# A change to a kernel

A Trainium2 kernel in raw Bass. Each change is traced through the code before it is run; then its result is given, and at the end why.

## The inputs

From the reference program:

~~~python
D_MODEL = 1024
BATCH = 1
SEQ = 256
DEPTH = 2
MIX_WIDTH = D_MODEL
CONV_CH = MIX_WIDTH // 2
CONV_GROUPS = 8
CONV_K = 31
DIFF_WIDTH = MIX_WIDTH - CONV_CH
HEAD_DIM = 64
N_DIFF_HEADS = DIFF_WIDTH // (2 * HEAD_DIM)
D_FF = 2816
NUM_BUCKETS = 32
MAX_DISTANCE = 128
BLOCK_Q = 128
EPS = 1e-6
IN_COLS = 2 * CONV_CH + 3 * DIFF_WIDTH
CHUNK = 64
N_MIXERS = 2
N_A_LAYERS = (DEPTH + 1) // 2
N_B_LAYERS = DEPTH // 2
RET_HEADS = 4
RET_QK_DIM = D_MODEL // RET_HEADS
RET_V_DIM = 2 * RET_QK_DIM
RET_V_WIDTH = RET_HEADS * RET_V_DIM
RET_IN_WIDTH = 2 * D_MODEL + 2 * RET_V_WIDTH
ROPE_BASE = 10000.0
SGU_BLOCK = 128
SGU_GROUPS = 8
SGU_FFN = 6 * D_MODEL
SGU_HALF = SGU_FFN // 2
SGU_GROUP_DIM = SGU_HALF // SGU_GROUPS
PEER_HEADS = 8
PEER_NKEYS = 128
PEER_EXPERTS = PEER_NKEYS * PEER_NKEYS
PEER_KEY_DIM = 256
PEER_HALF = PEER_KEY_DIM // 2
PEER_TOPK = 16
PEER_TOKEN_BLOCK = 128
_drawn_inputs = setup_inputs
def setup_inputs(seed=0):
    out = dict(first_inputs(seed))
    for name, value in second_inputs(seed + 1).items():
        if name != "x":
            out[name + "_2"] = value
    return out
def setup_inputs(seed=0):
    import zlib
    import numpy as np
    out = dict(_drawn_inputs(seed))
    spreads = {}
    factors = {'ffn1_norm': 3.404,
     'conv_norm': 10.678,
     'q_norm': 4.033,
     'k_norm': 4.764,
     'subln_norm': 3.705,
     'ffn2_norm': 4.675,
     'norm_mix_2': 2.771,
     'norm_ffn_2': 23.808,
     'sgu_b_in_2': 8.0,
     'sgu_ln_g_2': 27.723,
     'sgu_ln_b_2': 64.0,
     'sgu_b_s_2': 11.794}
    for name, (base, spread) in spreads.items():
        noise = np.random.default_rng([zlib.crc32(name.encode()), seed]).standard_normal(out[name].shape)
        drawn = base * np.exp(spread * noise) if base else spread * noise
        out[name] = __import__('jax').numpy.asarray(drawn.astype(out[name].dtype))
    for name, factor in factors.items():
        out[name] = (out[name] * factor).astype(out[name].dtype)
    return out
~~~

## The kernel

This version passes the check below. Parts that the changes do not touch are left out, as marked.

~~~python
import math
import numpy as np
import concourse.bass as bass
from concourse import mybir
from contextlib import ExitStack
FP = mybir.dt.float32
FR = mybir.dt.float32r
HF = mybir.dt.float16
U32 = mybir.dt.uint32
I32 = mybir.dt.int32
ALU = mybir.AluOpType
ACT = mybir.ActivationFunctionType
X = mybir.AxisListType.X
T = 256
D = 1024
KT = 8
# ... lines 17 to 42 left out
class Queue:
    def __init__(self, sem):
        self.sem, self.count, self.items, self.seen = sem, 0, [], {}
    def wait(self, *tokens):
        for t in tokens:
# ... lines 48 to 53 left out
            if self.seen.get(id(sem), 0) < value:
                self.seen[id(sem)] = value
                self.items.append(lambda e, sem=sem, value=value: e.wait_ge(sem, value))
    def do(self, fn, after=(), mark=True):
        self.wait(*after)
        if not mark:
            self.items.append(fn)
            return None
        self.count += 1
        self.items.append(lambda e: fn(e).then_inc(self.sem, 1))
        return (self.sem, self.count)
    def dma(self, dst, src, sem, value, after=()):
        self.wait(*after)
        self.items.append(lambda e: e.dma_start(dst, src).then_inc(sem, 16))
# ... lines 68 to 71 left out
class Slots:
# ... lines 73 to 77 left out
    def free(self, i, *tokens):
        self.tokens[i] = list(tokens)
def build(nc, a, out):
    ctx = ExitStack()
    with ctx:
        def sb(name, shape, dt=FP):
            return ctx.enter_context(nc.sbuf_tensor(name, shape, dt))[:]
# ... lines 85 to 87 left out
        x = sb("x", [128, KT, T])
        hh_ = sb("h_hi", [128, KT, T], FR)
        hl_ = sb("h_lo", [128, KT, T], FR)
        sq = sb("sq", [128, 2, T])
        tmp_h = sb("tmp_h", [128, 3, T])
        ident = sb("ident", [128, 128])
        ones = sb("ones", [128, 128])
        half1 = sb("half1", [128, 128])
        iota = sb("iota", [128, 128], HF)
        iota16 = sb("iota16", [128, 16], HF)
# ... lines 98 to 103 stand in the diff
        subg = sb("subg", [128, L])
        raw_t = sb("raw", [128, NRAW, 2 * UNIT])
        whi = sb("w_hi", [128, NPAIR, UNIT], FR)
        wlo = sb("w_lo", [128, NPAIR, UNIT], FR)
        NA = 29000
        arena_at = (nc.sbuf_base + 31) // 32 * 32
        sb("arena", [128, NA])
        def place(at, *shape, dt=FP):
            n = int(np.prod(shape))
            assert at % 8 == 0 and at + (n if dt is not HF else (n + 1) // 2) <= NA
            v = nc.alloc_sbuf_tensor_at(f"at{at}_{nc.next_id()}", [128, n], dt, offset=arena_at + 4 * at)[:]
            if len(shape) > 1:
                names = "abcd"[:len(shape)]
                v = v.rearrange(f"p ({' '.join(names)}) -> p {' '.join(names)}",
                                **{k: s for k, s in zip(names[1:], shape[1:])})
            return v
        psum = [ctx.enter_context(nc.psum_tensor(f"ps{i}", [128, 512], FP))[:] for i in range(8)]
        scratch = nc.dram_tensor("bias_rows", (4, 384), FP, kind="Internal").ap()
        def col(name, l=0):
            c, n = COLS[(name, l)]
            return cols[:, c:c + n]
        A_BIAS = NA - 4 * 384
        class Carve:
            def __init__(self):
                self.at = 0
            def __call__(self, *shape, dt=FP):
                v = place(self.at, *shape, dt=dt)
                n = int(np.prod(shape))
                self.at += (n if dt is not HF else (n + 1) // 2) + 7 & ~7
                return v
        order = []
        def add(src, n, lo="v", n0=0):
            for i in range(n0, n0 + n):
                order.append((src[i], lo))
        for l in range(L):
# ... lines 139 to 142 left out
            add(a["w_out"][l], 4)
# ... lines 144 to 178 left out
        class Stream:
# ... lines 180 to 183 left out
            def split(self):
                src, lo = order[self.chunk]
                raw = raw_t[:, self.chunk % NRAW, self.half * UNIT:(self.half + 1) * UNIT]
                if isinstance(lo, tuple):
                    n = 2 * lo[1] + self.half
                    c = mod[:, n // 48, n % 48:n % 48 + 1]
                    t = dve.do(lambda e: e.tensor_tensor_reduce(raw, raw, crow, 1.0, 0.0, ALU.mult, ALU.add, c),
                               after=[t_raw[self.chunk], t_crow])
                    self.t_ada = t
                else:
                    i = self.n_split % NPAIR
                    self.n_split += 1
                    hi, low = whi[:, i, :], wlo[:, i, :]
                    t = act.do(lambda e: e.activation(hi, raw, ACT.Copy), after=[t_raw[self.chunk], *self.pair_free[i]])
                    eng = dve if lo == "v" else pool
                    t = eng.do(lambda e: e.tensor_tensor(low, raw, hi.bitcast(FP), ALU.subtract), after=[t, *self.pair_free[i]])
                    self.ready.append((hi, low, t, i, src))
                self.half += 1
                if self.half == 2:
                    fetch(self.chunk + NRAW, [t])
                    self.half = 0
                    self.chunk += 1
# ... lines 206 to 212 left out
            def free(self, i, tok):
                self.pair_free[i] = [tok]
        stream = Stream()
        class Blocks:
            def __init__(self, src, n=0):
                self.src, self.n, self.k = src, 2 * n, BLK
            def take(self):
                if self.k == BLK:
                    self.hi, self.lo, self.tok, self.slot = stream.next(self.src[self.n // 2])
                    self.n += 1
                    self.k = 0
                c = slice(self.k * 128, (self.k + 1) * 128)
                self.k += 1
                return self.hi[:, c], self.lo[:, c], self.tok
            def used(self, tok):
                if self.k == BLK:
                    stream.free(self.slot, tok)
            def last(self):
                return self.k == BLK
        banks = Slots(psum[0:6])
        sum_bank = psum[7]
        conv_bank = psum[6]
        def mm(o, lhs, rhs, start, stop, after=(), mark=False, loose=False):
            return pe.do(lambda e: e.matmul(o, lhs, rhs, start=start, stop=stop, **({"skip_group_check": True} if loose else {})),
                         after=after, mark=mark)
        def mm3(o, lhs, rhs, start, stop, after=(), mark=False, loose=False):
# ... lines 239 to 241 left out
        def project(blocks, o, rhs, rhs_toks, after=()):
            n = len(rhs)
            for k in range(n):
                hi, lo, tok = blocks.take()
                last = k == n - 1 or blocks.last()
# ... lines 247 to 249 left out
        def project_rows(src, n, cols_done, t_h):
            vb = [banks.take() for _ in range(2)]
            for u in range(4):
                hi, lo, tok, slot = stream.next(src[2 * n + u // 2])
                for tt in range(2):
# ... lines 255 to 260 left out
                    if u == 3:
                        banks.free(vb[tt][0], cols_done(tt, vb[tt][1], t))
                stream.free(slot, t)
        def split(hi, lo, src, after, after_hi=()):
            t = act.do(lambda e: e.activation(hi, src, ACT.Copy), after=[*after, *after_hi])
            return dve.do(lambda e: e.tensor_tensor(lo, src, hi.bitcast(FP), ALU.subtract), after=[t])
        hk = [(hh_[:, k, :], hl_[:, k, :]) for k in range(KT)]
        s_c = [sem(f"s_c{i}") for i in range(8)]
        t_x = act.dma(x, a["x"], s_c[0], 16)
        t_cols = act.dma(cols, a["cols"], s_c[1], 16)
        t_id = act.dma(ident, a["ident"], s_c[2], 16)
        t_half = act.dma(half1, a["half1"], s_c[3], 16)
        iof = tmp_h[:, 0, 0:144]
        crow = place(A_BIAS - D, D)
        t_cr = act.dma(crow, a["c_2"].partition_broadcast(128), sem("s_cr"), 16)
        t_iof = act.dma(iof, a["iota"], s_c[4], 16)
        t_ones = dve.do(lambda e: e.memset(ones, 1.0))
        dve.do(lambda e: e.memset(epsc[:, 0:1], EPS), mark=False)
        t_eps = dve.do(lambda e: e.memset(epsc[:, 1:2], 0.0))
        t_io = dve.do(lambda e: e.tensor_copy(iota, iof[:, 0:128]), after=[t_iof])
        t_io = dve.do(lambda e: e.tensor_copy(iota16, iof[:, 128:144]))
        act.wait(t_cols, t_x, t_eps)
        dve.wait(t_cols, t_x, t_eps)
        pe.wait(t_ones, t_id, t_half, t_x)
        pool.wait(t_cols)
        t_lams = [None]
        def lambdas():
            t = dve.do(lambda e: e.tensor_tensor(lam[:, 0:4], col("lam_q"), col("lam_k"), ALU.mult))
            bi, b, fr = banks.take()
            t = mm(b[:, 0:4], ones, lam[:, 0:4], True, True, after=[t, *fr], mark=True)
            t = act.do(lambda e, b=b: e.activation(lam[:, 4:8], b[:, 0:4], ACT.Exp), after=[t])
            banks.free(bi, t)
            t = dve.do(lambda e: e.tensor_tensor(lam[:, 8:10], lam[:, 6:8], lam[:, 4:6], ALU.subtract), after=[t])
            for l in range(L):
                li = 0.8 - 0.6 * math.exp(-0.3 * l)
                dve.do(lambda e, l=l, li=li: e.tensor_scalar(lam[:, 10 + l:11 + l], lam[:, 8 + l:9 + l], -li, None, ALU.add), after=[t])
                t_lams[0] = dve.do(lambda e, l=l, li=li: e.tensor_scalar(subg[:, l:l + 1], col("subln_norm", l), 1.0 - li, None, ALU.mult))
        t_crow = act.do(lambda e: e.activation(crow, crow, ACT.Silu), after=[t_cr])
        for k in range(NRAW):
            fetch(k, [t_x])
        def rstd(r, bank_ap, t_sum, width, after=()):
# ... lines 302 to 320 stand in the diff
                t = dve.do(lambda e: e.tensor_tensor(hl_[:, m, :], o, hh_[:, m, :].bitcast(FP), ALU.subtract), after=[t_hi[m]])
                state["tmp"][m % 3] = [t]
                toks.append(t)
            for m in range(KT):
# ... lines 325 to 331 stand in the diff
                if shifts is not None:
                    t = act.do(lambda e, m=m, o=o: e.activation(o, o, ACT.Identity, bias=shifts[:, m:m + 1]), after=[t])
                t_hi[m] = act.do(lambda e, m=m, o=o: e.activation(hh_[:, m, :], o, ACT.Copy), after=[t])
                if m >= 1:
                    lower(m - 1)
# ... lines 337 to 344 stand in the diff
                if m >= 1:
                    sum_square(m - 1, t_sq, m == 1, False)
                s = scale if isinstance(scale, float) else scale[:, m:m + 1]
                t = dve.do(lambda e, m=m, b=b, s=s: e.scalar_tensor_tensor(x[:, m, :], b[:, 0:T], s, x[:, m, :], ALU.mult, ALU.add),
                           after=[t, t_x[m]])
# ... lines 350 to 365 stand in the diff
                if f in hooks:
                    hooks[f]()
                bi, b, fr = banks.take()
# ... lines 369 to 388 stand in the diff
        t_oh = act.dma(oh, a["onehot"], s_c[6], 16)
        t_an = act.dma(anti, a["anti"], s_c[7], 16)
        s_bi = sem("s_bi")
        t_b = [None, None]
        def bias_rows():
            bi, b, fr = banks.take()
            t = mm(b[0:4, 0:384], relb, oh, True, True, after=[t_rb, t_oh, *fr], mark=True)
            t = dve.do(lambda e: e.tensor_copy(brow, b[0:4, 0:384]), after=[t])
            banks.free(bi, t)
            t = pool.dma(scratch, brow, s_bi, 16, after=[t])
            for hh in range(4):
                t_b[0] = pool.dma(skew[:, hh * 256:(hh + 1) * 256],
                                  bass.AP(tensor=scratch.tensor, offset=hh * 384, ap=[[1, 128], [1, 256]]), s_bl, 16 * (hh + 1), after=[t])
        def bias_tiles():
            for g in range(2):
                bi, b, fr = banks.take()
                t = mm(b, anti, skew[:, g * 512:(g + 1) * 512], True, True, after=[t_an, t_b[0], *fr], mark=True)
                b3 = b.rearrange("p (h c) -> p h c", h=2)
# ... lines 407 to 413 stand in the diff
            ytmp = carve(2, T)
            qk = carve(4, 2, T)
            v = carve(2, 512)
            s = [carve(2, 384) for _ in range(4)]
            ac = [carve(384) for _ in range(4)]
            aT = [carve(384) for _ in range(2)]
            sqa = [carve(2, T) for _ in range(4)]
# ... lines 421 to 433 stand in the diff
            pool.wait(*arena_free[0])
            t_pad = dve.do(lambda e: e.memset(u[:, :, 0:30], 0.0))
            cw = col("conv_w", l)
            cb = col("conv_b", l)
            t_y = [None] * 4
            t_u, t_sg = [], [[], []]
            def tap(k, i):
                return cw[:, k * 4 + i:k * 4 + i + 1]
            def conv_dve(k):
                if k == 0:
                    t_y[0] = dve.do(lambda e: e.tensor_scalar(y[:, 0, :], u[:, 0, 0:T], tap(0, 0), cb[:, 0:1], ALU.mult, ALU.add),
                                    after=[t_u[0], t_pad])
                else:
                    t_y[0] = dve.do(lambda e: e.scalar_tensor_tensor(y[:, 0, :], u[:, 0, k:k + T], tap(k, 0), y[:, 0, :], ALU.mult, ALU.add),
                                    after=[t_y[0]])
            t_dg = [[] for _ in range(4)]
            def conv_pe(n):
                i, k, j = 1 + n // 31, n % 31, n % 4
                t = act.do(lambda e: e.activation(diag[j], ident, ACT.Copy, scale=tap(k, i)), after=t_dg[j])
                t = mm(conv_bank[:, 0:T], diag[j], u[:, i, k:k + T], k == 0, k == 30,
                       after=[t, t_u[i], t_pad, *(state["conv_free"] if k == 0 else ())], mark=True)
                t_dg[j] = [t]
                if k == 30:
                    t_y[i] = act.do(lambda e: e.activation(y[:, i, :], conv_bank[:, 0:T], ACT.Identity, bias=cb[:, i:i + 1]), after=[t])
                    state["conv_free"] = [t_y[i]]
# ... lines 459 to 465 left out
            def conv_pool():
                i = 3
                for k in range(31):
                    if k == 0:
                        t_y[i] = pool.do(lambda e: e.tensor_scalar(y[:, i, :], u[:, i, 0:T], tap(0, i), cb[:, i:i + 1], ALU.mult, ALU.add),
                                         after=[t_u[i], t_pad])
                    else:
                        j = k % 2
                        t = pool.do(lambda e, k=k, j=j: e.tensor_scalar(ytmp[:, j, :], u[:, i, k:k + T], tap(k, i), None, ALU.mult),
                                    after=[t_y[i]])
                        t_y[i] = pool.do(lambda e, j=j: e.tensor_tensor(y[:, i, :], y[:, i, :], ytmp[:, j, :], ALU.add), after=[t])
            def glu(i):
                bi, b, fr = banks.take()
# ... lines 479 to 498 stand in the diff
                j = i % 2
                r = rs_[j]
                t_r, t_b2 = rstd(r, b2, t2, 64, after=t_rs[j])
# ... lines 502 to 514 stand in the diff
            def scores(hh):
                sj = s[hh]
                for m in range(2):
                    bi, b, fr = banks.take()
                    q = qk[64 * m:64 * m + 64, hh, 0, :]
                    k_ = qk[64 * m:64 * m + 64, hh, 1, :]
                    mm(b[:, 0:128], q[:, 0:128], k_[:, 0:128], True, True, after=[t_qk[hh], *fr])
                    t = mm(b[:, 128:384], q[:, 128:256], k_, True, True, mark=True)
                    t = dve.do(lambda e, b=b, m=m: e.scalar_tensor_tensor(
                        sj[:, m, :], b[:, 0:384], 0.125, bias[:, hh, :], ALU.mult, ALU.add), after=[t, t_b[1]])
                    banks.free(bi, t)
                    c = hh * 4 + m * 2
                    dve.do(lambda e, m=m, c=c: e.tensor_reduce(nm[:, c:c + 1], sj[:, m, 0:128], X, ALU.max, negate=True), after=[t], mark=False)
                    t = dve.do(lambda e, m=m, c=c: e.tensor_reduce(nm[:, c + 1:c + 2], sj[:, m, 128:384], X, ALU.max, negate=True))
                    act.do(lambda e, m=m, c=c: e.activation(sj[:, m, 0:128], sj[:, m, 0:128], ACT.Exp, bias=nm[:, c:c + 1], accum_out=den[:, c:c + 1]),
                           after=[t], mark=False)
                    t_e[hh] = act.do(lambda e, m=m, c=c: e.activation(sj[:, m, 128:384], sj[:, m, 128:384], ACT.Exp, bias=nm[:, c + 1:c + 2], accum_out=den[:, c + 1:c + 2]))
            t_comb = [None] * 4
            def combine(hh):
                c, acj, sj = hh * 4, ac[hh], s[hh]
                t = dve.do(lambda e: e.reciprocal(den[:, c:c + 4], den[:, c:c + 4]), after=[t_e[hh]])
                t = dve.do(lambda e: e.tensor_scalar(den[:, c + 2:c + 4], den[:, c + 2:c + 4], lam[:, 10 + l:11 + l], None, ALU.mult), after=[t, t_lams[0]])
                dve.do(lambda e: e.tensor_scalar(acj[:, 0:128], sj[:, 0, 0:128], den[:, c:c + 1], None, ALU.mult), after=[t], mark=False)
                t = dve.do(lambda e: e.tensor_scalar(acj[:, 128:384], sj[:, 0, 128:384], den[:, c + 1:c + 2], None, ALU.mult))
                dve.do(lambda e: e.scalar_tensor_tensor(acj[:, 0:128], sj[:, 1, 0:128], den[:, c + 2:c + 3], acj[:, 0:128], ALU.mult, ALU.add), after=[t], mark=False)
                t_comb[hh] = dve.do(lambda e: e.scalar_tensor_tensor(acj[:, 128:384], sj[:, 1, 128:384], den[:, c + 3:c + 4], acj[:, 128:384], ALU.mult, ALU.add))
            t_aT, t_tr, ob = [[], []], [None] * 4, {}
            def turn(hh):
                bi, b, fr = banks.take()
                pe.wait(t_comb[hh], *fr)
                for z in range(3):
                    t = pe.do(lambda e, z=z: e.transpose(b[:, z * 128:(z + 1) * 128], ac[hh][:, z * 128:(z + 1) * 128], ident), mark=z == 2)
                t_tr[hh] = act.do(lambda e: e.activation(aT[hh % 2], b[:, 0:384], ACT.Copy), after=[t, *t_aT[hh % 2]])
                banks.free(bi, t_tr[hh])
            def attend(hh):
                bi, b, fr = banks.take()
                aTj = aT[hh % 2]
                mm(b[:, 0:T], v[:, 0, hh * 128:(hh + 1) * 128], aTj[:, 0:256], True, False, after=[t_tr[hh], *t_v, *fr])
                t = mm(b[:, 128:T], v[:, 1, hh * 128:(hh + 1) * 128], aTj[:, 256:384], False, True, mark=True)
                t_aT[hh % 2] = [t]
                t1 = act.do(lambda e: e.activation(sqa[hh][:, 0, :], b[:, 0:T], ACT.Square), after=[t, *t_sqa[hh]])
                ob[hh] = (bi, b, t1)
            t_cat = [None] * 8
            def finish(hh):
                bi, b, t1 = ob[hh]
# ... lines 560 to 564 left out
                t_r, t_b2 = rstd(r, b2[:, 0:T], t2, 128, after=t_rs[j])
                banks.free(b2i, t_b2)
                t3 = dve.do(lambda e: e.scalar_tensor_tensor(ctmp[j], b[:, 0:T], subg[:, l:l + 1], r, ALU.mult, ALU.mult),
# ... lines 568 to 572 left out
            def conv_finish():
# ... lines 574 to 580 left out
                t_r, t_b = rstd(r, b[:, 0:T], t, 512, after=t_rs[0])
                banks.free(bi, t_b)
                t3 = []
                for i in range(4):
                    t3.append(dve.do(lambda e, i=i: e.scalar_tensor_tensor(y[:, i, :], y[:, i, :], col("conv_norm", l)[:, i:i + 1], r, ALU.mult, ALU.mult),
                                     after=[t_r, t_y[i]]))
                t_rs[0] = [t3[-1]]
                for i in range(4):
                    t = act.do(lambda e, i=i: e.activation(y[:, i, :], y[:, i, :], ACT.Silu), after=[t3[i]])
                    t_cat[i] = split(cat_hi[:, i, :], cat_lo[:, i, :], y[:, i, :], [t])
# ... lines 591 to 604 left out
            project_rows(a["w_v"][l], 0, v_done, t_h)
# ... lines 606 to 609 left out
                fill(3, 8)
                turn(i)
                if i >= 1:
                    attend(i - 1)
                if i >= 2:
                    finish(i - 2)
            fill(31, 4)
            attend(3)
            finish(2)
# ... lines 619 to 626 stand in the diff
            for w, (name, c) in enumerate((("norm_mix_2", 8), ("norm_ffn_2", 32))):
                t2 = dve.do(lambda e, w=w, name=name, c=c: e.scalar_tensor_tensor(
                    gs[:, l, 8 * w:8 * w + 8], mod[:, l, c:c + 8], 1.0, col(name, l), ALU.add, ALU.mult), after=[t])
            return t2
        A_TRI = A_BIAS - D - 3 * T
        tri = place(A_TRI, 3, T)
        dm = place(A_BIAS, 4, 384)
        t_ret = {}
        def rotary_table():
            at = A_TRI - 5 * T
            posi = place(at, T, dt=I32)
            ang, nr, w0, tp = (place(at + (k + 1) * T, T) for k in range(4))
            t_ret["dm"] = pool.dma(dm, a["decay"], sem("s_dm"), 16, after=arena_free[0])
            t = pool.dma(posi, a["positions_2"].partition_broadcast(128), sem("s_pos"), 16)
            t = dve.do(lambda e: e.tensor_copy(tp, posi), after=[t])
            t = dve.do(lambda e: e.tensor_scalar(ang, tp, col("inv_freq"), None, ALU.mult), after=[t])
# ... lines 643 to 647 left out
            for which, (off, bias_v) in ((1, (0.0, 0.0)), (0, (0.25, math.pi / 2))):
                t = dve.do(lambda e, off=off: e.tensor_scalar(w0, ang, 1.0 / (2 * math.pi), off, ALU.mult, ALU.add), after=[t])
# ... lines 650 to 652 left out
                for c in (C1, c2, c3):
                    t = dve.do(lambda e, c=c, src=src: e.scalar_tensor_tensor(w0, nr, -c, src, ALU.mult, ALU.add), after=[t])
# ... lines 655 to 658 left out
                t = act.do(lambda e, which=which: e.activation(tri[:, which, :], w0, ACT.Sin), after=[t])
            t_ret["tri"] = dve.do(lambda e: e.tensor_copy(tri[:, 2, :], tri[:, 0, :]), after=[t])
        def retention(t_x, t_mod):
# ... lines 662 to 666 left out
            sg = carve(16, T)
            cat_hi = place(sg_at, 16, T, dt=FR)
            cat_lo = carve(16, T, dt=FR)
            tmp = [carve(2, 2, T) for _ in range(2)]
            pw = [carve(384) for _ in range(4)]
            sqa = [carve(2, T) for _ in range(4)]
# ... lines 673 to 680 left out
            t_h = norm(t_x, gs[:, 0, 0:8], shifts=mod[:, 0, 0:8])
# ... lines 682 to 706 left out
            t_g, t_cat = [], [None] * 16
# ... lines 708 to 723 left out
            def attend(hh):
                yb[hh] = []
                for e2 in range(2):
                    bi, b, fr = banks.take()
                    for z in range(2):
                        c = hh * 512 + (2 * e2 + z) * 128
                        mm(b[:, z * T:(z + 1) * T], v[:, 0, c:c + 128], pw[hh][:, 0:T], True, False, after=[t_pw[hh], *t_v, *fr])
                        t2 = mm(b[:, z * T + 128:(z + 1) * T], v[:, 1, c:c + 128], pw[hh][:, T:384], False, True, mark=z == 1)
                    j = 2 * (hh % 2) + e2
                    t3 = act.do(lambda e, b=b, j=j: e.activation(sqa[j].rearrange("p a b -> p (a b)"), b, ACT.Square), after=[t2, *t_sqa[j]])
                    yb[hh].append((bi, b, t3))
            def finish(hh):
                b2i, b2, fr2 = banks.take()
                for z in range(4):
                    j = 2 * (hh % 2) + z // 2
                    t4 = mm(b2[:, 0:T], ones, sqa[j][:, z % 2, :], z == 0, z == 3, after=[yb[hh][z // 2][2], *(fr2 if z == 0 else ())], mark=z == 3)
                t_sqa[2 * (hh % 2)] = t_sqa[2 * (hh % 2) + 1] = [t4]
                r = rs_[hh % 2]
                t_r, t_b2 = rstd(r, b2[:, 0:T], t4, 512, after=t_rs[hh % 2])
                banks.free(b2i, t_b2)
                t5s = []
                for e2 in range(2):
                    o = 4 * hh + 2 * e2
                    tj = tmp[e2][:, 0]
                    t5s.append(dve.do(lambda e, o=o, tj=tj: e.tensor_tensor(tj, sg[:, o:o + 2, :], r.unsqueeze(1).broadcast_to([128, 2, T]), ALU.mult),
                                      after=[t_r, t_g[2 * hh + e2], *t_tmp[e2]]))
                t_rs[hh % 2] = [t5s[-1]]
                for e2 in range(2):
                    bi, b, _ = yb[hh][e2]
                    tj = tmp[e2][:, 0]
                    t5s[e2] = dve.do(lambda e, tj=tj, b=b: e.tensor_tensor(tj, b.rearrange("p (a b) -> p a b", a=2), tj, ALU.mult), after=[t5s[e2]])
                    banks.free(bi, t5s[e2])
                for e2 in range(2):
                    o = 4 * hh + 2 * e2
                    t6 = split(cat_hi[:, o:o + 2, :], cat_lo[:, o:o + 2, :], tmp[e2][:, 0], [t5s[e2]])
                    t_tmp[e2] = [t6]
                    t_cat[o] = t_cat[o + 1] = t6
            for n in range(8):
                gate(n)
                if n < 4:
                    scores(n)
                if n % 2 == 1:
                    attend(n // 2)
# ... lines 767 to 773 stand in the diff
            carve = Carve()
            u = carve(24, T)
            z_hi = place(0, 24, T, dt=FR)
            v_at = carve.at
            v = carve(2, 3072)
            z_lo = place(v_at, 2, 3072, dt=FR)
            wsT = carve(8, 128)
            bs = carve(8, 128)
            bin_ = carve(3072)
# ... lines 783 to 787 left out
            fr0 = list(arena_free[0])
# ... lines 789 to 793 left out
            t_h = norm(t_x, gs[:, 1, 0:8], shifts=mod[:, 1, 0:8])
            t_tb = [None]
            def spatial():
                t = dve.do(lambda e: e.memset(wsT[64:128, :, 0:64], 0.0), after=[t_ws])
                t_w = t
                for g in range(2):
                    bi, b, fr = banks.take()
                    t = mm(b, ones, wsT.rearrange("p a b -> p (a b)")[:, g * 512:(g + 1) * 512], True, True, after=[t_w, *fr], mark=True)
                    t = dve.do(lambda e, g=g, b=b: e.tensor_copy(rs.rearrange("p a b -> p (a b)")[:, g * 512:(g + 1) * 512], b), after=[t])
                    banks.free(bi, t)
                for c in range(24):
                    t_tb[0] = dve.do(lambda e, c=c: e.scalar_tensor_tensor(tb[:, c, :], rs[:, c // 3, :], col("sgu_ln_b_2")[:, c:c + 1], bs[:, c // 3, :], ALU.mult, ALU.add),
                                  after=[t, t_bs])
            t_vv = []
            for c in range(6):
                def v_done(tt, b, t, c=c):
                    sl = v[:, tt, c * 512:(c + 1) * 512]
                    t2 = dve.do(lambda e: e.tensor_tensor(sl, b, bin_[:, c * 512:(c + 1) * 512], ALU.add), after=[t, t_bv])
                    o = tt * 6 + c
                    t_vv.append(act.do(lambda e: e.activation(sl, sl, ACT.Gelu_apprx_tanh, accum_out=st[:, o:o + 1]), after=[t2]))
# ... lines 814 to 837 left out
            t_u, t_z, t_zt = [], [], [[], [], []]
            def u_tiles(n):
                bi, b, fr = banks.take()
                project(wu, b[:, 0:T], hk, t_h, after=fr)
                t = project(wu, b[:, T:2 * T], hk, t_h)
                for z in range(2):
                    t1 = act.do(lambda e, z=z: e.activation(u[:, 2 * n + z, :], b[:, z * T:(z + 1) * T], ACT.Gelu_apprx_tanh,
                                                            bias=col("sgu_b_in_2")[:, 2 * n + z:2 * n + z + 1]), after=[t])
                banks.free(bi, t1)
                t_u.extend([t1, t1])
            def z_tiles(n):
                two, tz = (2 * n, 2 * n + 1), {}
                for c in two:
                    bi, b, fr = banks.take()
                    for bb in range(2):
                        t = mm(b[:, bb * 128:(bb + 1) * 128], v[:, bb, c * 128:(c + 1) * 128], wsT[:, c // 3, :], True, True,
                               after=[t_vn[bb], *fr], mark=bb == 1)
                    j = c % 3
                    tz[c] = dve.do(lambda e, c=c, j=j, b=b: e.scalar_tensor_tensor(
                        zt[j].rearrange("p (a b) -> p a b", a=2), b[:, 0:T].rearrange("p (a b) -> p a b", a=2), col("sgu_ln_g_2")[:, c:c + 1],
                        tb[:, c, :].unsqueeze(1).broadcast_to([128, 2, 128]), ALU.mult, ALU.add), after=[t, t_tb[0], *t_zt[j]])
                    banks.free(bi, tz[c])
                for c in two:
                    j = c % 3
                    tz[c] = dve.do(lambda e, c=c, j=j: e.tensor_tensor(zt[j], zt[j], u[:, c, :], ALU.mult), after=[tz[c], t_u[c]])
                for c in two:
                    tz[c] = act.do(lambda e, c=c: e.activation(z_hi[:, c, :], zt[c % 3], ACT.Copy), after=[tz[c]])
                for c in two:
                    j = c % 3
                    t = dve.do(lambda e, c=c, j=j: e.tensor_tensor(z_lo[:, :, c * 128:(c + 1) * 128], zt[j].rearrange("p (a b) -> p a b", a=2),
                                                                   z_hi[:, c, :].bitcast(FP).rearrange("p (a b) -> p a b", a=2), ALU.subtract), after=[tz[c]])
                    t_zt[j] = [t]
                    t_z.append(t)
            ln_mean()
            for n in range(12):
                u_tiles(n)
                if n < 4:
                    for k in range(3):
                        ln_squares(3 * n + k)
                if n in (1, 3):
                    ln_scale(n // 2)
                if n >= 5:
# ... lines 880 to 886 stand in the diff
        def peer(l, t_x):
            fr0 = list(arena_free[0])
            NI = 32
            carve = Carve()
            G = [carve(NI // 2, T) for _ in range(3)]
            scratch_end = carve.at
            R = carve(NRING, T)
            p_hi = [carve(T, dt=FR) for _ in range(4)]
# ... lines 895 to 925 left out
            t_ioa = dve.do(lambda e: e.tensor_copy(ioa, iota16.unsqueeze(2).broadcast_to([128, 16, 128])))
            t_iot = dve.do(lambda e: e.tensor_copy(iot, iota.unsqueeze(2).broadcast_to([128, 128, 16])))
            t_h = norm(t_x, gs[:, l, 8:16], shifts=mod[:, l, 24:32])
# ... lines 929 to 947 left out
            BIG = -3.0e38
            t_q, t_s = [[], []], [[], []]
            n_u = 0
            for n in range(8):
# ... lines 952 to 967 left out
                for tt, z in four:
                    t1 = dve.do(lambda e, tt=tt, z=z, Sj=Sj, vj=vj: e.max(vj[:, tt, z, 0:8], Sj[:, tt, z, :]), after=[t])
                for tt, z in four:
                    dve.do(lambda e, tt=tt, z=z, n=n, Sj=Sj, vj=vj: e.max_index(idx[tt][:, 2 * n + z, 0:8], vj[:, tt, z, 0:8], Sj[:, tt, z, :]), after=[t1], mark=False)
                for tt, z in four:
                    t1 = dve.do(lambda e, tt=tt, z=z, Sj=Sj, S2j=S2j, vj=vj: e.match_replace(S2j[:, tt, z, :], vj[:, tt, z, 0:8], Sj[:, tt, z, :], BIG))
                for tt, z in four:
                    t1 = dve.do(lambda e, tt=tt, z=z, S2j=S2j, vj=vj: e.max(vj[:, tt, z, 8:16], S2j[:, tt, z, :]), after=[t1])
                for tt, z in four:
                    t1 = dve.do(lambda e, tt=tt, z=z, n=n, S2j=S2j, vj=vj: e.max_index(idx[tt][:, 2 * n + z, 8:16], vj[:, tt, z, 8:16], S2j[:, tt, z, :]), after=[t1])
                for tt in range(2):
                    t1 = dve.do(lambda e, tt=tt, Sj=Sj, vj=vj: e.tensor_tensor(
# ... lines 980 to 1001 left out
            for tt in range(2):
# ... lines 1003 to 1024 left out
                t2 = dve.do(lambda e, gx=gx: e.tensor_tensor(gx[:, 2, :].rearrange("p (k h) -> p h k", h=8), gx8,
# ... lines 1026 to 1048 left out
            def g_onehots(qt, gg):
# ... lines 1050 to 1056 left out
                for w in range(2):
                    t1 = dve.do(lambda e, w=w: e.tensor_tensor(Ah[j][:, w], eqA, gp[:, w, t0:t0 + 16].unsqueeze(1).broadcast_to([128, NI, 16]), ALU.mult),
# ... lines 1059 to 1088 left out
            NP = 64
# ... lines 1090 to 1102 left out
            for n in range(NP):
# ... lines 1104 to 1109 left out
                for e2 in range(2):
# ... lines 1111 to 1116 left out
                    w_hi, w_lo, tok, slot = stream.next(a["peer_v"][l][n])
                    last = n == NP - 1 and e2 == 1
                    for m in range(8):
                        c = slice(m * 128, (m + 1) * 128)
                        t = mm3(acc[m // 2][:, (m % 2) * T:(m % 2 + 1) * T], (w_hi[:, c], w_lo[:, c]), (p_hi[k4], p_lo[k4]),
                                n == 0 and e2 == 0 and m % 2 == 0, last,
                                after=[tok, t_ps[2 * n + e2], *(acc_free if n == 0 else ())], mark=m == 7, loose=True)
                    t_acc = t
                    stream.free(slot, t)
# ... lines 1126 to 1130 left out
            toks, mine = [None] * KT, []
            for m in (6, 7, 0, 1, 2, 3, 4, 5):
                toks[m] = dve.do(lambda e, m=m: e.scalar_tensor_tensor(x[:, m, :], acc[m // 2][:, (m % 2) * T:(m % 2 + 1) * T], mod[:, l, 40 + m:41 + m],
                                                                       x[:, m, :], ALU.mult, ALU.add), after=[t_acc, t_x[m]])
                mine.append(m)
            state["sum_free"] = [toks[7]]
            for n, m in enumerate(mine):
                sum_square(m, square(m, toks[m]), n == 0, n == KT - 1)
            for k in range(2):
                banks.free(k, *ub.tokens[k])
                banks.free(2 + k, *gb.tokens[k])
                banks.free(4 + k, toks[5])
# ... lines 1143 to 1156 stand in the diff
        dve.wait(t_mod)
        t_xs = retention(t_xs, t_mod)
        t_xs = peer(0, t_xs)
        t_xs = sgu(t_xs)
        t_xs = peer(1, t_xs)
        fin = place(0, KT, T)
        dve.wait(*arena_free[0])
        t_o = norm(t_xs, col("norm_final_2"), dst=fin)
        s_out = sem("s_out")
        for m in range(KT):
# ... lines 1167 to 1188 left out
def kernel(**inputs):
# ... lines 1190 to 1195 left out
    def blocks(w):
# ... lines 1197 to 1240 left out
    oh = _np.zeros((64, 384), f4)
    ok = dist >= 0
    oh[_bucket(_np.maximum(dist, 0))[ok], _np.nonzero(ok)[0]] = 1.0
# ... lines 1244 to 1289 left out
~~~

## The check

Each version is built for the chip and then run in the instruction-level simulator with its race detector on. The run must end, and the outputs must be finite and agree with the reference within bounds. A version can fail by a data race, a semaphore race, a deadlock, NaN or inf, wrong values, a read of memory that it has not written, or a refusal by the build. The simulator fills memory that was never written with NaN and refuses most reads of bytes that still belong to an earlier tile.

## Change 1, to the kernel above

~~~diff
--- before.py
+++ after.py
@@ -98,6 +98,8 @@
         cols = sb("cols", [128, NCOL])
         epsc = sb("epsc", [128, 2])
         rr = sb("rr", [128, T])
+        rcol = sb("rcol", [128, 2])
+        rdiag = tmp_h[:, 2, :].rearrange("p (a b) -> p a b", a=2)
         mod = sb("mod", [128, L, 48])
         gs = sb("gs", [128, L, 16])
         lam = sb("lam", [128, 20])
@@ -302,19 +304,33 @@
             t1 = act.do(lambda e: e.activation(r, bank_ap, ACT.Sqrt, scale=1.0 / width, bias=epsc[:, 0:1]),
                         after=[t_sum, *after])
             return dve.do(lambda e: e.reciprocal(r, r), after=[t1]), t1
-        state = {"sq": [[], []], "rr": [], "tmp": [[t_io], [], []], "sum_free": [], "conv_free": []}
+        state = {"sq": [[], []], "tmp": [[t_io], [], []], "sum_free": [], "conv_free": []}
         def square(m, tok):
             j = m % 2
             return act.do(lambda e: e.activation(sq[:, j, :], x[:, m, :], ACT.Square), after=[tok, *state["sq"][j]])
         def sum_square(m, tok, first, last):
             j = m % 2
-            t = mm(sum_bank[:, 0:T], ones, sq[:, j, :], first, last, after=[tok, *(state["sum_free"] if first else ())], mark=True)
+            for tt in range(2):
+                t = mm(sum_bank[:, tt:tt + 1], sq[:, j, tt * 128:(tt + 1) * 128], ones[:, 0:1], first and tt == 0, last,
+                       after=[tok, *(state["sum_free"] if first else ())], mark=tt == 1, loose=True)
             state["sq"][j] = [t]
             if last:
                 state["sum"] = t
+        def token_scale():
+            t = act.do(lambda e: e.activation(rcol, sum_bank[:, 0:2], ACT.Sqrt, scale=1.0 / D, bias=epsc[:, 0:1]), after=[state["sum"]])
+            t = dve.do(lambda e: e.reciprocal(rcol, rcol), after=[t])
+            for tt in range(2):
+                t1 = dve.do(lambda e, tt=tt: e.tensor_scalar(rdiag[:, tt, :], ident, rcol[:, tt:tt + 1], None, ALU.mult), after=[t])
+                t2 = mm(sum_bank[:, 128 + tt * 128:256 + tt * 128], ones, rdiag[:, tt, :], True, True, after=[t1], mark=tt == 1)
+            t = act.do(lambda e: e.activation(rr, sum_bank[:, 128:384], ACT.Copy), after=[t2])
+            state["sum_free"] = [t]
+            return t
+        def scale_split(m, tok, gains):
+            g = gains[:, m:m + 1]
+            t = act.do(lambda e: e.activation(hh_[:, m, :], x[:, m, :], ACT.Copy, scale=g), after=[tok])
+            return dve.do(lambda e: e.scalar_tensor_tensor(hl_[:, m, :], x[:, m, :], g, hh_[:, m, :].bitcast(FP), ALU.mult, ALU.subtract), after=[t])
         def norm(src_toks, gains, shifts=None, dst=None):
-            t_r, t_b = rstd(rr, sum_bank[:, 0:T], state["sum"], D, after=state["rr"])
-            state["sum_free"] = [t_b]
+            t_r = token_scale()
             toks, t_hi = [], {}
             def lower(m):
                 o = tmp_h[:, m % 3, :]
@@ -325,7 +341,6 @@
                 o = tmp_h[:, m % 3, :] if dst is None else dst[:, m, :]
                 t = dve.do(lambda e, m=m, o=o: e.scalar_tensor_tensor(o, x[:, m, :], gains[:, m:m + 1], rr, ALU.mult, ALU.mult),
                            after=[t_r, src_toks[m], *(state["tmp"][m % 3] if dst is None else ())])
-                state["rr"] = [t]
                 if dst is not None:
                     toks.append(t)
                     continue
@@ -337,8 +352,8 @@
             if dst is None:
                 lower(KT - 1)
             return toks
-        def add_out(blocks, rhs, rhs_toks, t_x, scale):
-            toks = []
+        def add_out(blocks, rhs, rhs_toks, t_x, scale, next_gains=None):
+            toks, t_h = [], []
             for m in range(KT):
                 bi, b, fr = banks.take()
                 t = project(blocks, b[:, 0:T], rhs, rhs_toks, after=fr)
@@ -350,16 +365,18 @@
                 banks.free(bi, t)
                 toks.append(t)
                 t_sq = square(m, t)
+                if next_gains is not None:
+                    t_h.append(scale_split(m, t, next_gains))
             sum_square(KT - 1, t_sq, False, True)
-            return toks
+            return toks, t_h
         arena_free = [[]]
-        def ffn(l, which, t_x, hooks={}):
+        def ffn(l, which, t_x, t_h, next_gains, hooks={}):
             carve = Carve()
             a_hi, a_lo = carve(22, T, dt=FR), carve(22, T, dt=FR)
-            sg = [carve(T) for _ in range(2)]
+            sg = [carve(2, T) for _ in range(2)]
             assert carve.at <= A_BIAS - D
             t_sg = [[], []]
-            t_h = norm(t_x, col(f"{which}_norm", l))
+            t_r = token_scale()
             gu = Blocks(a[f"{which}_gu"][l])
             t_a = []
             for f in range(22):
@@ -369,20 +386,22 @@
                 project(gu, b[:, 0:T], hk, t_h, after=fr)
                 t = project(gu, b[:, T:2 * T], hk, t_h)
                 i = f % 2
-                t1 = act.do(lambda e, b=b, i=i: e.activation(sg[i], b[:, 0:T], ACT.Silu), after=[t, *t_sg[i], *arena_free[0]])
-                t2 = dve.do(lambda e, b=b, i=i: e.tensor_tensor(sg[i], sg[i], b[:, T:2 * T], ALU.mult), after=[t1])
-                banks.free(bi, t2)
-                t2 = split(a_hi[:, f, :], a_lo[:, f, :], sg[i], [t2])
+                t = dve.do(lambda e, b=b, i=i: e.tensor_tensor(sg[i], b.rearrange("p (a b) -> p a b", a=2), rr.unsqueeze(1).broadcast_to([128, 2, T]), ALU.mult),
+                           after=[t, t_r, *t_sg[i], *arena_free[0]])
+                banks.free(bi, t)
+                t1 = act.do(lambda e, i=i: e.activation(sg[i][:, 0], sg[i][:, 0], ACT.Silu), after=[t])
+                t2 = dve.do(lambda e, i=i: e.tensor_tensor(sg[i][:, 0], sg[i][:, 0], sg[i][:, 1], ALU.mult), after=[t1])
+                t2 = split(a_hi[:, f, :], a_lo[:, f, :], sg[i][:, 0], [t2])
                 t_sg[i] = [t2]
                 t_a.append(t2)
-            t_x = add_out(Blocks(a[f"{which}_down"][l]), [(a_hi[:, f, :], a_lo[:, f, :]) for f in range(22)], t_a, t_x, 0.5)
-            arena_free[0] = [t_x[-1]]
+            t_x = add_out(Blocks(a[f"{which}_down"][l]), [(a_hi[:, f, :], a_lo[:, f, :]) for f in range(22)], t_a, t_x, 0.5, next_gains)
+            arena_free[0] = [t_x[0][-1]]
             return t_x
         bias = place(A_BIAS, 4, 384)
-        relb = place(12000, 4)[0:64, :]
-        oh = place(12016, 384)[0:64, :]
-        brow = place(12512, 384)[0:4, :]
-        anti = place(13024, 128)
+        relb = place(12288, 4)[0:64, :]
+        oh = place(12304, 384)[0:64, :]
+        brow = place(12688, 384)[0:4, :]
+        anti = place(13072, 128)
         skew = place(13200, 1024)
         s_bl = sem("s_bl")
         t_rb = act.dma(relb, a["rel_bias"], s_c[5], 16)
@@ -407,7 +426,7 @@
                 dve.do(lambda e, g=g, b3=b3: e.tensor_copy(bias[:, 2 * g:2 * g + 2, 128:384], b3), after=[t], mark=False)
                 t_b[1] = dve.do(lambda e, g=g, b3=b3: e.tensor_copy(bias[:, 2 * g:2 * g + 2, 0:128], b3[:, :, 128:256]))
                 banks.free(bi, t_b[1])
-        def mixer(l, t_x):
+        def mixer(l, t_x, t_h, next_gains):
             carve = Carve()
             u = carve(4, 286)
             y = carve(4, T)
@@ -421,13 +440,13 @@
             rs_ = [carve(2 * T) for _ in range(2)]
             diag = [carve(128) for _ in range(4)]
             cat_hi, cat_lo = carve(8, T, dt=FR), carve(8, T, dt=FR)
-            sg = [carve(T) for _ in range(2)]
+            sg = [carve(2, T) for _ in range(2)]
             ctmp = [carve(T) for _ in range(2)]
             nm = carve(32)
             den = carve(32)
             assert carve.at <= A_BIAS - D
             t_ct, t_rs, t_sqa = [[], []], [[], []], [[] for _ in range(4)]
-            t_h = norm(t_x, col("mix_norm", l))
+            t_r = token_scale()
             win = Blocks(a["w_in"][l])
             dve.wait(*arena_free[0])
             act.wait(*arena_free[0])
@@ -479,20 +498,24 @@
                 project(win, b[:, 0:T], hk, t_h, after=fr)
                 t = project(win, b[:, T:2 * T], hk, t_h)
                 j = i % 2
-                t1 = act.do(lambda e: e.activation(sg[j], b[:, T:2 * T], ACT.Sigmoid), after=[t, *t_sg[j]])
-                t2 = dve.do(lambda e: e.tensor_tensor(u[:, i, 30:286], sg[j], b[:, 0:T], ALU.mult), after=[t1])
+                t = dve.do(lambda e: e.tensor_tensor(sg[j], b.rearrange("p (a b) -> p a b", a=2), rr.unsqueeze(1).broadcast_to([128, 2, T]), ALU.mult),
+                           after=[t, t_r, *t_sg[j]])
+                banks.free(bi, t)
+                t1 = act.do(lambda e: e.activation(sg[j][:, 1], sg[j][:, 1], ACT.Sigmoid), after=[t])
+                t2 = dve.do(lambda e: e.tensor_tensor(u[:, i, 30:286], sg[j][:, 0], sg[j][:, 1], ALU.mult), after=[t1])
                 t_sg[j] = [t2]
-                banks.free(bi, t2)
                 t_u.append(t2)
             qkb, t_qk = {}, [None] * 4
             def qk_project(i):
                 bi, b, fr = banks.take()
                 project(win, b[:, 0:T], hk, t_h, after=fr)
                 t = project(win, b[:, T:2 * T], hk, t_h)
-                sqj = sqa[i].rearrange("p a b -> p (a b)")
-                qkb[i] = (bi, b, act.do(lambda e: e.activation(sqj, b, ACT.Square), after=[t]))
+                t = dve.do(lambda e: e.tensor_tensor(qk[:, i], b.rearrange("p (a b) -> p a b", a=2), rr.unsqueeze(1).broadcast_to([128, 2, T]), ALU.mult),
+                           after=[t])
+                banks.free(bi, t)
+                qkb[i] = act.do(lambda e: e.activation(sqa[i], qk[:, i], ACT.Square), after=[t])
             def qk_norm(i):
-                bi, b, t1 = qkb[i]
+                t1 = qkb[i]
                 b2i, b2, fr2 = banks.take()
                 t2 = mm(b2, half1, sqa[i].rearrange("p a b -> p (a b)"), True, True, after=[t1, *fr2], mark=True)
                 t_sqa[i] = [t2]
@@ -502,13 +525,12 @@
                 banks.free(b2i, t_b2)
                 for w, nn in ((0, "q_norm"), (1, "k_norm")):
                     t3 = dve.do(lambda e, w=w, nn=nn: e.scalar_tensor_tensor(
-                        qk[:, i, w, :], b[:, w * T:(w + 1) * T], col(nn, l), r[:, w * T:(w + 1) * T], ALU.mult, ALU.mult), after=[t_r])
+                        qk[:, i, w, :], qk[:, i, w, :], col(nn, l), r[:, w * T:(w + 1) * T], ALU.mult, ALU.mult), after=[t_r])
                 t_rs[j] = [t3]
-                banks.free(bi, t3)
                 t_qk[i] = t3
             t_v = []
             def v_done(tt, b, t):
-                t2 = act.do(lambda e: e.activation(v[:, tt, :], b, ACT.Copy), after=[t])
+                t2 = act.do(lambda e: e.activation(v[:, tt, :], b, ACT.Copy, scale=rcol[:, tt:tt + 1]), after=[t, t_r])
                 t_v.append(t2)
                 return t2
             t_e = [None] * 4
@@ -619,8 +641,8 @@
             fill(31, 62)
             finish(3)
             conv_finish()
-            t_x = add_out(Blocks(a["w_out"][l]), [(cat_hi[:, i, :], cat_lo[:, i, :]) for i in (4, 5, 6, 7, 0, 1, 2, 3)], t_cat[4:] + t_cat[:4], t_x, 1.0)
-            arena_free[0] = [t_x[-1]]
+            t_x = add_out(Blocks(a["w_out"][l]), [(cat_hi[:, i, :], cat_lo[:, i, :]) for i in (4, 5, 6, 7, 0, 1, 2, 3)], t_cat[4:] + t_cat[:4], t_x, 1.0, next_gains)
+            arena_free[0] = [t_x[0][-1]]
             return t_x
         def modulation(l):
             t = dve.do(lambda e: e.tensor_tensor(mod[:, l, :], mod[:, l, :], col("ada_b_2", l), ALU.add), after=[stream.t_ada])
@@ -767,7 +789,7 @@
                 if n % 2 == 0 and n >= 2:
                     finish(n // 2 - 1)
             finish(3)
-            t_x = add_out(Blocks(a["ret_out"]), [(cat_hi[:, i, :], cat_lo[:, i, :]) for i in range(16)], t_cat, t_x, mod[:, 0, 16:24])
+            t_x, _ = add_out(Blocks(a["ret_out"]), [(cat_hi[:, i, :], cat_lo[:, i, :]) for i in range(16)], t_cat, t_x, mod[:, 0, 16:24])
             arena_free[0] = [t_x[-1]]
             return t_x
         def sgu(t_x):
@@ -880,7 +902,7 @@
                     z_tiles(n - 5)
             for n in range(7, 12):
                 z_tiles(n)
-            t_x = add_out(Blocks(a["sgu_out"]), [(z_hi[:, c, :].rearrange("p (a b) -> p a b", a=2), z_lo[:, :, c * 128:(c + 1) * 128]) for c in range(24)], t_z, t_x, mod[:, 1, 16:24])
+            t_x, _ = add_out(Blocks(a["sgu_out"]), [(z_hi[:, c, :].rearrange("p (a b) -> p a b", a=2), z_lo[:, :, c * 128:(c + 1) * 128]) for c in range(24)], t_z, t_x, mod[:, 1, 16:24])
             arena_free[0] = [t_x[-1]]
             return t_x
         s_keys = sem("s_keys")
@@ -1143,14 +1165,15 @@
             state["conv_free"] = [toks[5]]
             arena_free[0] = [toks[5]]
             return toks
-        t_xs = [t_x] * KT
+        t_xs, t_h = [t_x] * KT, []
         for m in range(KT):
             t = square(m, t_x)
+            t_h.append(scale_split(m, t_x, col("ffn1_norm", 0)))
             sum_square(m, t, m == 0, m == KT - 1)
         for l in range(L):
-            t_xs = ffn(l, "ffn1", t_xs, {2: bias_rows, 6: lambdas, 12: bias_tiles} if l == 0 else {})
-            t_xs = mixer(l, t_xs)
-            t_xs = ffn(l, "ffn2", t_xs, {4: rotary_table} if l == 1 else {})
+            t_xs, t_h = ffn(l, "ffn1", t_xs, t_h, col("mix_norm", l), {2: bias_rows, 6: lambdas, 12: bias_tiles} if l == 0 else {})
+            t_xs, t_h = mixer(l, t_xs, t_h, col("ffn2_norm", l))
+            t_xs, t_h = ffn(l, "ffn2", t_xs, t_h, col("ffn1_norm", 1) if l == 0 else None, {4: rotary_table} if l == 1 else {})
         for l in range(L):
             t_mod = modulation(l)
         act.wait(t_mod)
~~~

### Trace

1. Hunks in order.
 - New `rcol` [128,2]; `rdiag` is a view of `tmp_h[:, 2, :]`.
 - `state["rr"]` goes. `sum_square` writes columns 0 and 1 of `sum_bank` (psum[7]) with tokens on partitions. `token_scale` and `scale_split` are new; `norm` calls `token_scale`.
 - `add_out` gains `next_gains`, fills `hh_`/`hl_`, and returns two lists.
 - `ffn`: `sg` is [2, T] and the product with `rr` comes after the matmul. `relb`, `oh`, `brow`, `anti` move.
 - `mixer`: `sg` grows; `glu`, `qk_project`, `v_done` apply `rr` or `rcol` late.
 - Callers unpack tuples; the driver seeds `t_h`.

2. PSUM bits in `sum_square`. For m=0, tt=0, start is True: the bank's bits clear and column 0 is written. For tt=1, `first and tt == 0` is False: column 1 has a clear bit, so it overwrites. For m=1..7 both columns add. As the Trainium skill's PSUM page states, a start clears bits, not data, so groups at disjoint columns with one start are sound. Shapes: stationary `sq` slice 128x128, moving `ones[:, 0:1]`, output [128,1]; entry p of column tt is the sum for token tt*128+p. In the peer order 6,7,0..5, `n == 0` marks the first, so the same holds.

3. `token_scale` arithmetic. `rcol` becomes 1/sqrt(mean+eps) per token. `rdiag[:, tt, :]` is `ident` times `rcol`, a diagonal; `ones` against it puts rcol of token q in column q on every partition. The two matmuls fill columns 128:256 and 256:384 and the copy reads 128:384, so all of it is written. Their start=True clears the bits of columns 0 and 1, but those sums were already consumed by the Sqrt, and the next chain starts afresh.

4. Does PE write psum[7] while ACT reads it? The matmul waits t1, t1 follows the reciprocal, and that follows the Sqrt. The final copy waits t2, the marked last matmul. The next `sum_square` waits `state["sum_free"] = [t]`, that copy. After peer it waits `toks[7]`. Peer's own `acc_free` line is not printed; the state entry it could use is still maintained.

5. `ident` on DVE: `dve.wait(t_cols, t_x, t_eps)` lacks t_id. The reciprocal waits ACT, ACT waits `state["sum"]` from PE, and `pe.wait(t_ones, t_id, ...)` precedes that. The DMA is therefore ordered before the DVE read.

6. With `state["rr"]` removed, can ACT overwrite `rr` under a DVE reader? The copy waits t2, t2 waits t1, a DVE instruction issued after every earlier `rr` reader on the strict FIFO DVE. The semaphore value for t1 counts all earlier marked DVE instructions, the readers included, so they have completed. `rcol` likewise: its DVE readers complete before the copy, and `v_done`'s read on ACT completes before the next Sqrt, since `attend`'s PE matmul waits `t_v` and that Sqrt waits `state["sum"]`, a later PE matmul; the DVE reciprocal waits on that Sqrt.

7. `rdiag` aliases temporary slot 2. In `norm`, m=2 writes `tmp_h[:, 2, :]` after `t_r`, which follows the matmuls reading `rdiag`. In the other direction, m=5's last reader is `lower(5)` on DVE, ahead of the next `token_scale` by DVE order plus its wait through PE and ACT; ACT's reads of that slot precede `lower(5)` through `t_hi[m]`. `iof` uses slot 0 only.

8. `scale_split` writes `hh_[:, m]` during `add_out`. Are PE reads of the old `hk` finished? tok is the x update, which waits the output projection of tile m. PE matmuls complete in program order, and every gu, qk, glu and v matmul was issued before it. `hl_` follows the ACT token. ACT reads x*g into float32r and DVE subtracts that from x*g, giving the residue. The per-partition `scale=g` is the form `diag` already uses with `tap`. The next x update of tile m comes after `hl_` in DVE order, and hence after the ACT read.

9. Seeding: eight `scale_split` calls wait t_x, with cols already waited on by both engines; the list has 8 entries. Each later list has 8 too. The last `ffn2` receives None and `retention` calls `norm`, which writes `hk` itself. `t_x[0][-1]` takes the last x token from the tuple; `retention` and `sgu` unpack it.

10. Arena: `ffn` takes 22*256*2 = 11264, plus 2*512 = 12288, exactly where `relb` begins. `relb` ends at 12292, `oh` spans 12304..12688, `brow` ..13072, `anti` ..13200, then `skew`. All are multiples of 8. `mixer`: 13176 through `sqa`, 14200, 14712, 18808, then `sg` 19832, `ctmp` 20344, 20408 at the end, below 26440. `rcol` adds a few bytes; the SBUF total cannot be formed.

11. FFN trip f=0: DVE multiplies the PSUM bank by broadcast `rr` (one PSUM input, legal), waiting t, t_r and arena_free. The bank is freed there; Silu waits that product, the gate multiply waits Silu, and `split` waits the multiply. At f=2, `t_sg[0]` is the DVE half of the split, which itself waited ACT's read. f=21 repeats this on i=1.

12. `glu` follows the same pattern and waits `t_r`. `qk_project` waits only `[t]`, although it reads `rr`. Is ACT's copy ordered? If any `glu` is emitted first, the DVE queue already waited t_r there. The order of those calls is in left-out lines; `win` is one sequential block stream, and the reference's `IN_COLS` puts the convolution columns first, consistent with `glu` leading. No printed line shows the opposite.

13. `qk_norm`: Square reads the scaled `qk`, so eps applies to the right quantity. The in-place update waits `t_r` of `rstd`, which follows PE's read of `sqa`, which follows Square. `t_qk[i]` is the second DVE write and covers the first. `v_done` scales rows tt*128+p by `rcol[:, tt]`, matching token partitions; its `t_r` follows the reciprocal through PE.

14. Deadlock: every token waited on is emitted earlier in program order. In `add_out`, `sum_square(m-1)` still follows project(m), and `square` waits the sum of the tile two before. No cycle appears.

15. Weighing: no fault found. The riskiest new access is the `rr` read in `qk_project`, covered by `glu`'s `after=[t, t_r, *t_sg[j]]` if `glu` leads. Next is the `rdiag` alias, closed by `t_r` in `norm`. The forecast is a pass.

Verdict before the run: it passes the check (chance of passing: 86 in 100).

### Result

The version passed the check.

## Why change 1 passed

A near version failed with a data race:

~~~text
RaceCondition: Single-core race (core 0)
WRITE(at11776_73_74) without proper synchronization with prior op READ(at12000_53_54) which is PE instruction #115, but this WRITE is only synchronized with PE instructions through #114.
Prior Instruction I-14090 :  PE Matmult wait:S[s_c6]>=16 out=[dt.float32@ps2_set:[[512, 4], [1, 384]]] in=[dt.float32@at12016_55_56_set:[[384, 64], [1, 384]], dt.float32@at12000_53_54_set:[[4, 64], [1, 4]]] start_tensor_calc=True stop_tensor_calc=True tile_size=(64, 32) tile_position=(0, 0)  update:S[s_pe]++1
[cut]
~~~

From that version to this one:

~~~diff
--- before.py
+++ after.py
@@ -399,8 +399,8 @@
             return t_x
         bias = place(A_BIAS, 4, 384)
-        relb = place(12000, 4)[0:64, :]
-        oh = place(12016, 384)[0:64, :]
-        brow = place(12512, 384)[0:4, :]
-        anti = place(13024, 128)
+        relb = place(12288, 4)[0:64, :]
+        oh = place(12304, 384)[0:64, :]
+        brow = place(12688, 384)[0:4, :]
+        anti = place(13072, 128)
         skew = place(13200, 1024)
         s_bl = sem("s_bl")
~~~

The near version broke in the arena. `ffn` now carves `sg = [carve(2, T) for _ in range(2)]`. After `a_hi` and `a_lo` end at 11264, `sg[0]` covers 11264..11776 and `sg[1]` covers 11776..12288. Before the change both `sg` tiles together ended at 11776, below `relb` at 12000.

The near version kept `relb` at 12000, inside the new `sg[1]`, and `oh` at 12016..12400, which begins inside it. Its message names WRITE(at11776), which is `sg[1]`, against READ(at12000) by PE #115, the `bias_rows` matmul of `relb` and `oh`. `bias_rows` is a hook at f=2. The write is likely the f=1 product: its `after=[t, t_r, ...]` waits, on PE, only for that trip's own matmul, so it knows PE through #114. Had that write come first, it would have overwritten the staged table; moving the addresses takes the table out of that write's way.

`place(12288, 4)` begins exactly where `sg[1]` ends, and `oh` 12304..12688, `brow` ..13072 and `anti` ..13200 stop at `skew`. The rule comes from the code and the message: bytes loaded at the start must lie outside every tile written before their last read.

On a chip. No chip run of this version is shown, and a pass in the simulator leaves that open.

The trace in hindsight. The forecast was right. Step 10 decided it: it summed `ffn` to 12288, "exactly where `relb` begins", and followed the staging tiles to 13200; recounted, every figure holds, the mixer's 20408 against 26440 included. Step 12 rested on left-out lines: the order of `glu` and `qk_project` was inferred from `IN_COLS`. The pass settles that doubt for the race detector's run, though not which line orders the read of `rr`. Step 4 also left peer's `acc_free` line unseen.

To carry over. When a scratch tile at the end of a carved arena grows, add up its new end against every tile placed at a fixed address, and check whether data staged there is still to be read when the scratch is first written.
